# A change to a kernel

A Trainium2 kernel in raw Bass. Each change is traced through the code before it is run; then its result is given, and at the end why.

## The inputs

From the reference program:

~~~python
D_MODEL = 1024
BATCH = 1
SEQ = 256
DEPTH = 1
CHUNK = 64
SB_HEAD_DIM = 64
SB_HEADS = 4
SB_WIDTH = SB_HEADS * SB_HEAD_DIM
Q_BLOCK = 128
SUB = 32
POOL_WINDOWS = (2, 4, 8, 16)
POOL_GROUPS = len(POOL_WINDOWS)
POOL_WIDTH = D_MODEL - SB_WIDTH
POOL_GROUP_DIM = POOL_WIDTH // POOL_GROUPS
N_BRANCHES = 2
IN_WIDTH = 3 * SB_WIDTH + POOL_WIDTH + N_BRANCHES * D_MODEL
N_EXPERTS = 32
TOP_K = 4
D_EXPERT = D_MODEL
SWIGLU_LIMIT = 7.0
SWIGLU_ALPHA = 1.702
EXPERT_BLOCK = 256
NORM_EPS = 1e-6
kernel_name = "hybrid_stickbreak_pool_moe_encoder"
_drawn_inputs = setup_inputs
def setup_inputs(seed: int = 0) -> dict:
    key = jax.random.key(seed)
    ks = jax.random.split(key, 24)
    L, D = DEPTH, D_MODEL
    def nrm(k, shape, scale):
        return jax.random.normal(k, shape, jnp.float32) * scale
    return {
        "x": nrm(ks[0], (BATCH, SEQ, D), 1.0),
        "c": nrm(ks[1], (BATCH, D), 1.0),
        "ada_w": nrm(ks[2], (L, D, 6 * D), 0.5 * D ** -0.5),
        "ada_b": nrm(ks[3], (L, 6 * D), 0.01),
        "pre1_g": 1.0 + nrm(ks[4], (L, D), 0.05),
        "post1_g": 1.0 + nrm(ks[5], (L, D), 0.05),
        "pre2_g": 1.0 + nrm(ks[6], (L, D), 0.05),
        "post2_g": 1.0 + nrm(ks[7], (L, D), 0.05),
        "w_in": nrm(ks[8], (L, D, IN_WIDTH), D ** -0.5),
        "pool_w": nrm(ks[9], (L, POOL_GROUPS, POOL_GROUP_DIM, POOL_GROUP_DIM), POOL_GROUP_DIM ** -0.5),
        "pool_b": nrm(ks[10], (L, POOL_GROUPS, POOL_GROUP_DIM), 0.01),
        "pool_scale": 1.0 + nrm(ks[11], (L, POOL_GROUPS, POOL_GROUP_DIM), 0.1),
        "w_br_attn": nrm(ks[12], (L, SB_WIDTH, D), SB_WIDTH ** -0.5),
        "w_br_pool": nrm(ks[13], (L, POOL_WIDTH, D), POOL_WIDTH ** -0.5),
        "w_out": nrm(ks[14], (L, D, D), D ** -0.5),
        "router_w": nrm(ks[15], (L, D, N_EXPERTS), D ** -0.5),
        "router_b": nrm(ks[16], (L, N_EXPERTS), 0.01),
        "w_gu": nrm(ks[17], (L, N_EXPERTS, D, 2 * D_EXPERT), D ** -0.5),
        "b_gu": nrm(ks[18], (L, N_EXPERTS, 2 * D_EXPERT), 0.01),
        "w_dn": nrm(ks[19], (L, N_EXPERTS, D_EXPERT, D), D_EXPERT ** -0.5),
        "b_dn": nrm(ks[20], (L, N_EXPERTS, D), 0.01),
    }
def setup_inputs(seed=0):
    import zlib
    import numpy as np
    out = dict(_drawn_inputs(seed))
    spreads = {}
    factors = {'post2_g': 4.141, 'pool_b': 2.732, 'b_gu': 8.0, 'b_dn': 8.0}
    for name, (base, spread) in spreads.items():
        noise = np.random.default_rng([zlib.crc32(name.encode()), seed]).standard_normal(out[name].shape)
        drawn = base * np.exp(spread * noise) if base else spread * noise
        out[name] = __import__('jax').numpy.asarray(drawn.astype(out[name].dtype))
    for name, factor in factors.items():
        out[name] = (out[name] * factor).astype(out[name].dtype)
    return out
~~~

## The kernel

This version passes the check below. Parts that the changes do not touch are left out, as marked.

~~~python
import concourse.bass as bass
from concourse import mybir
from contextlib import ExitStack
import math
P = 128
SEQ, D = 256, 1024
TT = SEQ // P
DB = D // P
BANK = 512
HEADS, HD = 4, 64
ATTN_W = HEADS * HD
POOL_W = D - ATTN_W
# ... lines 13 to 16 left out
EXPERTS, TOP_K = 32, 4
F = D
CAP = 64
# ... lines 20 to 40 left out
SLOTS = RING + LATE + EXTRA
# ... lines 42 to 49 left out
UNITS = GU_UNITS + DN_UNITS
assert UNITS == RING + LATE
ROUND = SLOTS // math.gcd(UNITS, SLOTS)
# ... lines 53 to 62 left out
def build(nc, x, c, ada_w, ada_b, pre1_g, post1_g, pre2_g, post2_g, w_in, pool_w, pool_b, pool_scale,
# ... lines 64 to 68 left out
    AX = mybir.AxisListType
    ctx = ExitStack()
    with ctx:
# ... lines 72 to 85 left out
        x_sb = sb("x_sb", [P, TT, D])
        hT = sb("hT", [P, DB, SEQ])
        vu = sb("vu", [P, TT, D])
        merged = sb("merged", [P, TT, D])
        area = sb("area", [P, 4096])
        area2 = sb("area2", [P, 3 * 1536])
        area3 = sb("area3", [P, 6 * SEQ + PB * GROUP])
        spread = sb("spread", [P, D])
        bgu_sb = sb("bgu_sb", [3 * EXPERTS, 2 * F])
        bdn_sb = sb("bdn_sb", [EXPERTS, D])
        rw_sb = sb("rw_sb", [P, DB, EXPERTS])
        rb_sb = sb("rb_sb", [1, EXPERTS])
        modrow = sb("modrow", [P, BANK])
# ... lines 99 to 102 left out
        stat = sb("stat", [P, 16])
# ... lines 104 to 106 left out
        top_f = sb("top_f", [P, TT, TOP_K])
        top_e = sb("top_e", [P, TT, TOP_K])
        top_g = sb("top_g", [P, TT, TOP_K])
# ... lines 110 to 112 left out
        gate = sb("gate", [P, TT, EXPERTS])
        rank = sb("rank", [P, TT, EXPERTS])
# ... lines 115 to 117 left out
        def k(name):
            a, b = CONSTS[name]
            if a >= bands_end:
                a, b = a + SLOT_W - N_BANDS, b + SLOT_W - N_BANDS
            return const[:, a:b]
# ... lines 123 to 125 left out
        ident, ones = k("ident"), k("ones")
        band0 = k("band0").rearrange("p (g t) -> p g t", t=SEQ)
        band1 = k("band1").rearrange("p (g t) -> p g t", t=P)
        slot = k("slot").rearrange("p (c s) -> p c s", s=P)
        gates = area[:, :].rearrange("p (t n) -> p t n", t=TT)
# ... lines 131 to 144 left out
        poolT = area2[:, 1536:3072].rearrange("p (b t) -> p b t", t=SEQ)
        prod = area2[:, 3072:3072 + 1024].rearrange("p (a n) -> p a n", a=2)
        diag = area2[:, 0:1024].rearrange("p (b n) -> p b n", n=P)
        junk = area2[:, 3072:4096]
        tail = area2[:, 1024:3072].rearrange("p (t n) -> p t n", t=TT)
        h2T = vu.rearrange("p t n -> p (t n)").rearrange("p (b t) -> p b t", t=SEQ)
        yspread, yacc = vu, merged
        hot = area[:, 0:256].rearrange("p (t r e) -> p t r e", t=TT, r=TOP_K)
        hotg = area[:, 256:512].rearrange("p (t r e) -> p t r e", t=TT, r=TOP_K)
        pick = area[:, 0:128].rearrange("p (t s) -> p t s", t=TT)
        pickg = area[:, 128:384].rearrange("p (t s) -> p t s", t=TT)
        xg = area[:, 384:896].rearrange("p (b s) -> p b s", s=CAP)
        xg_m = area[:, 896:1408].rearrange("p (b s) -> p b s", s=CAP)
        g_min, g_sig = area[:, 1408:1920], area[:, 1920:2432]
        u_clip, g_act, act_sb = area[:, 2432:2944], area[:, 2944:3456], area[:, 3456:3968]
        actT = area2[:, 3072:3584].rearrange("p (j s) -> p j s", s=P)
        ye = area2[:, 3584:4096]
        pickT = area2[:, 4096:4352]
        gateT = area2[0:EXPERTS, 4352:4608]
        esel = area[0:3 * EXPERTS, 3968:3968 + CAP // 2].bitcast(bf16)
# ... lines 165 to 170 stand in the diff
        bgu_in, bgu_rounded, bgu_rest = sem("bgu_in"), sem("bgu_rounded"), sem("bgu_rest")
        unit_in = [sem(f"unit_in{i}") for i in range(SLOTS)]
        unit_used = sem("unit_used")
        ada_weighed = sem("ada_weighed")
# ... lines 175 to 178 left out
        names = ("rows_turned", "cols_ready", "csig_ready", "cact_ready", "squares_ready", "var_ready",
                 "std_ready", "rstd_ready", "xhat_ready", "x_turned", "modrow_ready",
                 "modcol_done", "mod_ready", "h_low_ready", "q_done", "qk_ready", "in_done", "vu_ready",
                 "gates_ready", "z_done", "sp_part", "sp_ready", "sp_masked", "loga_done", "a_ready",
# ... lines 183 to 195 stand in the diff
        block = ctx.enter_context(nc.Block())
        def slot_of(u):
            return ring[:, u % RING, :]
        def part_of(p):
# ... lines 200 to 205 left out
        def expert_units(first, count, rnd, r):
            for j in range(first, first + count):
                at, in_mixer = place((UNITS * r + j) % SLOTS)
                yield at, 16 * (in_mixer + (UNITS * r + j) // SLOTS + 1) + 16 * TURNS * rnd
# ... lines 210 to 213 left out
        def used(engine, name, i):
# ... lines 215 to 217 left out
            else:
                engine.wait_ge(unit_used, DIRECT_UNITS.index(u) + 1)
# ... lines 220 to 242 left out
        def _(sp):
            sp.dma_start(const[:, 0:CONST_FIRST], consts[:, 0:CONST_FIRST]).then_inc(const_in, 16)
            sp.dma_start(x_sb[:, :, :], x[0].rearrange("(t p) n -> p t n", p=P)).then_inc(x_in, 16)
# ... lines 246 to 248 left out
            for u, (name, i) in enumerate(MIX_UNITS):
                dst = slot_of(u)
                if name.startswith("ada"):
                    j = int(name[3])
                    src = ada_v[:, i, j * 2 * D:(j + 1) * 2 * D]
                elif name == "w_in":
                    n, half = i // 2, i % 2
                    dst = dst.rearrange("p (k n) -> p k n", n=BANK)
                    src = win_v[:, 4 * half:4 * half + 4, n * BANK:(n + 1) * BANK]
                else:
                    w = {"br_attn": w_br_attn, "br_pool": w_br_pool, "w_out": w_out}[name]
                    dst = dst.rearrange("p (k n) -> p k n", n=D)
# ... lines 261 to 263 left out
            def expert(rnd, r, used_before):
                e = ROUND * rnd + r
# ... lines 266 to 275 left out
            def free_at_first(n):
# ... lines 277 to 283 left out
                elif n == SLOTS - 1:
                    sp.wait_ge(s["logit_done"], 1)
                elif n >= SLOTS:
                    free_again(n)
            def free_again(n):
                sp.wait_ge(unit_used, N_DIRECT + 1 - SLOTS + n)
# ... lines 290 to 299 left out
        def _(pe):
            mm = nc.tensor.matmul
# ... lines 302 to 308 left out
            def project_split(name, i, bank, n_k):
                for half, whi, wlo in parts_of(name, i):
                    kk = 2 * i + half
# ... lines 312 to 321 left out
            def ada_rows(j, bank):
                for kk in range(DB):
# ... lines 324 to 328 left out
                    last.then_inc(unit_used, 1)
            def ada_summed(j, bank):
# ... lines 331 to 334 left out
                last.then_inc(s["ada_done"], 1)
# ... lines 336 to 341 left out
            def spread_over(n, bank):
                pe.wait_ge(s["diag_ready"], n)
                for h in range(2):
                    last = mm(ps[:, bank + h, :], ones, diag[:, 4 * h:4 * h + 4, :], start=True, stop=True)
                last.then_inc(s["spread_done"], 1)
# ... lines 347 to 359 left out
            for half in range(2):
                for q, whi, wlo in parts_of("w_in", half):
                    pe.wait_ge(act_lo_ready, 2 * half + q + 1)
                    for k2 in range(2):
                        kk = 4 * half + 2 * q + k2
# ... lines 365 to 372 left out
            def in_block(n):
                for half in range(2):
                    for q, whi, wlo in parts_of("w_in", 2 * n + half):
                        for t in range(TT):
                            at = slice(t * P, (t + 1) * P)
                            o = ps[:, 2 * ((n - 1) % 2) + t, :]
                            for k2 in range(2):
                                kk = 4 * half + 2 * q + k2
# ... lines 381 to 415 left out
            for head in range(HEADS):
# ... lines 417 to 419 left out
                last = mm(o[:, P:SEQ], vu[:, 1, head * HD:(head + 1) * HD], a1[:, par, b, :], start=False, stop=True,
                          skip_group_check=True)
            last.then_inc(s["o_done"], 1)
            for b in range(PB):
                for g in range(len(WINDOWS)):
# ... lines 425 to 428 left out
                    mm(o, vu[:, 0, ATTN_W + lo:ATTN_W + hi], band0[:, g, :], start=True, stop=True)
                    last = mm(o[:, P:SEQ], vu[:, 1, ATTN_W + lo:ATTN_W + hi], band1[:, g, :], start=False, stop=True,
# ... lines 431 to 443 left out
            for g in (0, 2, 1, 3):
                if g == 1:
                    pe.wait_ge(s["even_done"], 1)
                for ob, olo, ohi in parts(g):
                    d0 = ob * P + olo - g * GROUP
                    ins = parts(g)
                    for n, (ib, ilo, ihi) in enumerate(ins):
                        last = mm(ps[olo:ohi, 5 + ob // 2, (ob % 2) * SEQ:(ob % 2 + 1) * SEQ],
# ... lines 452 to 460 left out
            w = slot_of(unit_of("br_attn", 0)).rearrange("p (k n) -> p k n", n=D)
            for t in range(TT):
                for h in range(2):
                    for b in range(2):
                        last = mm(ps[:, 2 * t + h, :], attnT[:, b, t * P:(t + 1) * P],
                                  w[:, b, h * BANK:(h + 1) * BANK], start=(b == 0), stop=(b == 1))
                    if (t, h) != (1, 1):
                        last.then_inc(s["brA_done"], 1)
            last.then_inc(unit_used, 1)
# ... lines 470 to 476 left out
            for t in range(TT):
                pe.wait_ge(s["brP_ready"], 4)
                for b in range(DB):
                    last = nc.tensor.transpose(mT_ps[:, b, t * P:(t + 1) * P], merged[:, t, b * P:(b + 1) * P], ident)
# ... lines 481 to 487 left out
            spread_over(1, 6)
# ... lines 489 to 491 left out
            pe.wait_ge(router_in, 32)
            for kk in range(DB):
                mm(ps[:, 4, 0:EXPERTS], diag[:, kk, :], rw_sb[:, kk, :], start=(kk == 0), stop=False)
# ... lines 495 to 513 stand in the diff
            last.then_inc(s["count_done"], 1)
            mm(ps[:, 3, 0:EXPERTS], k("before"), mask[:, 0, :], start=True, stop=True)
            mm(ps[:, 3, EXPERTS:2 * EXPERTS], k("before"), mask[:, 1, :], start=True, stop=False)
            mm(ps[:, 3, EXPERTS:2 * EXPERTS], ones, mask[:, 0, :], start=False, stop=True)\
                .then_inc(s["rank_done"], 1)
            pe.wait_ge(s["nchunk_ready"], 1)
            mm(ps[0:1, 5, 0:EXPERTS + 1], nchunk[:, 0:1], k("before_e")[0:EXPERTS, :], start=True, stop=True)
            mm(ps[0:1, 5, EXPERTS + 1:2 * EXPERTS + 1], nchunk[:, 0:1], ident[0:EXPERTS, 0:EXPERTS],
               start=True, stop=True).then_inc(s["base_done"], 1)
            def output_bias():
                pe.wait_ge(s["spread_ready"], 2)
                pe.wait_ge(s["gate_ready"], 1)
                for t in range(TT):
                    last = nc.tensor.transpose(ps[0:EXPERTS, 4, t * P:(t + 1) * P], gate[:, t, :], ident)
# ... lines 528 to 530 left out
                for t in range(TT):
                    for h in range(2):
                        last = mm(ps[:, TURN + 2 * t + h, :], gateT[:, t * P:(t + 1) * P],
                                  bdn_sb[:, h * BANK:(h + 1) * BANK], start=True, stop=True)
                last.then_inc(s["bias_done"], 1)
            def gather(g):
                pe.wait_ge(m["pick_ready"], g + 1)
                for b in range(DB):
                    for t in range(TT):
                        last = mm(ps[:, GATHER, b * CAP:(b + 1) * CAP], x_sb[:, t, b * P:(b + 1) * P],
# ... lines 541 to 558 stand in the diff
                    last = nc.tensor.transpose(ps[:, TURN, j * P:(j + 1) * P], act_sb[:, j * P:(j + 1) * P], ident)
# ... lines 560 to 565 stand in the diff
                    at, count = arrivals[fb // 2]
                    if fb % 2 == 0:
                        pe.wait_ge(unit_in[at], count)
                    w = slot_at(at).rearrange("p (k n) -> p k n", n=D)
                    lhs = actT[:, fb % 4, (fb // 4) * CAP:(fb // 4 + 1) * CAP]
                    for h in range(2):
                        last = mm(ps[CAP * h:CAP * h + CAP, DOWN, :], lhs, w[:, fb % 2, h * BANK:(h + 1) * BANK],
                                  start=(fb == 0), stop=(fb == DB - 1))
                        if release and fb and fb % 2 == 0 and h == 0:
# ... lines 575 to 593 stand in the diff
                        if not first:
                            scatter(g)
                        turn_pick(g)
                last.then_inc(m["gu_done"], 1)
            def chunk(g, of, of_before, last, last_before):
                gather(g)
                down(g, *of_before, last_before)
# ... lines 601 to 606 stand in the diff
                e, of, of_before = ROUND * rnd + r, (rnd, r), (rnd, r - 1) if r else (rnd - 1, ROUND - 1)
                def start(b0, last):
                    if isinstance(e, int) and e == 0:
                        first_chunk(last)
                    else:
                        chunk(b0, of, of_before, last, True)
                n = pe.value_load(base[0:1, bass.ds(e + EXPERTS + 1, 1)], min_val=1, max_val=CHUNKS)
                b0 = pe.value_load(base[0:1, bass.ds(e, 1)], min_val=0, max_val=MAX_CHUNKS)
                with pe.If(n > 1):
# ... lines 616 to 619 left out
                    final = pe.value_load(base[0:1, bass.ds(e + 2 * EXPERTS + 1, 1)], min_val=1,
# ... lines 621 to 624 left out
            pe.wait_ge(s["base_ready"], 2)
            for r in range(ROUND):
                expert(0, r)
            with pe.Fori(1, EXPERTS // ROUND) as rnd:
# ... lines 629 to 636 stand in the diff
            steps = [0]
            def link(ins):
                steps[0] += 1
                ins.then_inc(s["act_step"], 1)
                act.wait_ge(s["act_step"], steps[0])
# ... lines 642 to 650 left out
            def load_table(func):
                tables[0] += 1
                A(unread[:, tables[0]:tables[0] + 1], ident[:, 0:1], func)
# ... lines 654 to 663 left out
            def square_sums(src, at, done):
                for t in range(TT):
                    link(A(junk, src[:, t, :], ACT.Square, accum_out=stat[:, at + t:at + t + 1]))
                nc.scalar.activation(stat[:, 12:13], stat[:, at:at + 1], ACT.Copy).then_inc(s[done], 1)
            def std(n, at):
                act.wait_ge(s["var_ready"], n)
                A(stat[:, at:at + TT], stat[:, at:at + TT], ACT.Sqrt).then_inc(s["std_ready"], 1)
            def normed(n, at, src, dst, done):
                act.wait_ge(s["rstd_ready"], n)
                for t in range(TT):
                    A(dst[:, t, :], src[:, t, :], ACT.Copy, scale=stat[:, at + t:at + t + 1]).then_inc(s[done], 1)
# ... lines 675 to 677 left out
            square_sums(x_sb, 0, "squares_ready")
            std(1, 0)
            normed(1, 0, x_sb, xhat, "xhat_ready")
            act.wait_ge(s["cols_ready"], 1)
            A(csig[:, :], col("c"), ACT.Sigmoid).then_inc(s["csig_ready"], 1)
            def split_hi(*which):
                for p in which:
# ... lines 685 to 688 left out
                    A(w_hi[:, p % PAIRS, :], raw, ACT.Copy).then_inc(hi_ready, 1)
                    if p % 2:
                        weigh(u + 1)
            def weigh(u):
                while u < N_MIX and u not in SPLIT_UNITS:
                    if u in POOL_UNITS:
# ... lines 695 to 698 left out
                        A(ada_sum[1 + n // DB] if n % DB == 0 else slot_of(u), slot_of(u), ACT.Copy,
# ... lines 700 to 704 left out
            for b in range(4, DB):
                last = A(hT[:, b, :], xT_ps[:, b, :], ACT.Identity, scale=fac[:, 0, b:b + 1], bias=mod[:, b:b + 1])
            link(last)
            for c2 in range(4):
                if c2 < 2:
                    act.wait_ge(s["h_low_ready"], c2 + 1)
                A(act_hi[:, 2 * c2:2 * c2 + 2, :], hT[:, 2 * c2:2 * c2 + 2, :], ACT.Copy).then_inc(act_hi_ready, 1)
# ... lines 712 to 714 left out
            for n, scale in ((0, HD ** -0.5), (1, 1.0)):
# ... lines 716 to 719 left out
                A(qkT[:, 2 * n:2 * n + 2, :], ps[:, 4 + 2 * n:6 + 2 * n, 0:SEQ], ACT.Copy, scale=scale)\
# ... lines 721 to 726 left out
            A(e0v, z0, ACT.Abs).then_inc(s["act_step"], 1)
            A(e1v, z1, ACT.Abs).then_inc(s["act_step"], 1)
            steps[0] += 2
            act.wait_ge(s["act_step"], steps[0])
            for p, func, scale, bias in ((14, ACT.Exp, -1.0, 0.0), (15, ACT.Ln, 1.0, 1.0)):
                split_hi(p)
                link(A(area2[:, 1536:3072], area2[:, 1536:3072], func, scale=scale, bias=bias))
            A(stat[:, 13:14], stat[:, 0:1], ACT.Copy).then_inc(s["sp_part"], 1)
            def gate_block(n):
                for t in range(TT):
                    in_block_done(act, n, t)
                    A(gates[:, t, (n - 3) * BANK:(n - 2) * BANK], ps[:, 2 * ((n - 1) % 2) + t, :], ACT.Sigmoid)\
# ... lines 739 to 745 left out
            A(a0, z0.rearrange("p a (b q) -> p a b q", b=2), ACT.Exp).then_inc(s["a_ready"], 1)
            A(a1, z1.rearrange("p a (b q) -> p a b q", b=2), ACT.Exp).then_inc(s["a_ready"], 1)
# ... lines 748 to 751 left out
            A(attnT, ps[:, 4, :].rearrange("p (b t) -> p b t", t=SEQ), ACT.Copy)\
# ... lines 753 to 757 left out
            A(act_hi[:, 0:PB, :], poolT, ACT.Copy).then_inc(act_hi_ready, 1)
            split_hi(*range(31, 37))
            act.wait_ge(s["ada_done"], 2)
            A(modrow[:, :], ps[:, 1, :], ACT.Copy).then_inc(s["modrow_ready"], 1)
            act.wait_ge(s["m_turned"], 1)
            for n in range(4):
                A(act_hi[:, 2 * n:2 * n + 2, :], ps[:, 4 + n, :].rearrange("p (b t) -> p b t", t=SEQ), ACT.Copy)\
                    .then_inc(act_hi_ready, 1)
            def round_bias(first, rests):
                ge(act, bgu_rest, rests)
                at = slice(EXPERTS * first, 3 * EXPERTS if first != 1 else 2 * EXPERTS)
                A(bgu_parts[at], bgu_sb[at, :], ACT.Copy).then_inc(bgu_rounded, 1)
# ... lines 770 to 778 left out
            A(junk, y_ps[:, 0, :], ACT.Square, accum_out=stat[:, 2:3]).then_inc(s["y0_squared"], 1)
            act.wait_ge(s["y1_spread"], 1)
            act.wait_ge(s["y0_squared"], 1)
            link(A(junk, y_ps[:, 1, :], ACT.Square, accum_out=stat[:, 3:4]))
            A(stat[:, 12:13], stat[:, 2:3], ACT.Copy).then_inc(s["squares_ready"], 1)
            std(2, 2)
            for t in range(TT):
                act.wait_ge(s["x1_ready"], t + 1)
# ... lines 787 to 794 stand in the diff
                .then_inc(s["spread_ready"], 1)
            act.wait_ge(s["logit_ready"], 1)
            A(top_e[:, :, :], top_f[:, :, :], ACT.Exp).then_inc(s["exp_ready"], 1)
            round_bias(2, 3)
            load_table(ACT.Sigmoid)
            def back(g, end=False):
                act.wait_ge(m["gmin_ready"], g)
                A(g_sig, g_min, ACT.Sigmoid, scale=ALPHA).then_inc(m["sig_ready"], 1)
                act.wait_ge(m["turned"], g)
                A(actT, ps[:, TURN, :].rearrange("p (j s) -> p j s", s=P), ACT.Copy).then_inc(m["actT_ready"], 1)
                if end:
                    load_table(ACT.Sqrt)
                act.wait_ge(m["down_done"], g)
                A(ye, ps[:, DOWN, :], ACT.Copy).then_inc(m["ye_ready"], 1)
            def front(g):
                act.wait_ge(m["pick_turned"], g + 1)
                A(pickT, ps[:, DOWN, 0:2 * P], ACT.Copy).then_inc(m["pickT_ready"], 1)
            act.wait_ge(s["base_ready"], 2)
            def more_chunks(e):
                b0 = act.value_load(base[0:1, bass.ds(e, 1)], min_val=0, max_val=MAX_CHUNKS)
                n = act.value_load(base[0:1, bass.ds(e + EXPERTS + 1, 1)], min_val=1, max_val=CHUNKS)
# ... lines 816 to 821 left out
            A(gateT[:, :], ps[0:EXPERTS, 4, 0:SEQ], ACT.Copy).then_inc(s["gateT_ready"], 1)
            act.wait_ge(s["bias_done"], 1)
            A(yacc[:, :, :], ps[:, TURN:8, :].rearrange("p (t h) n -> p t (h n)", t=TT), ACT.Copy)\
                .then_inc(m["acc_ready"], 1)
            more_chunks(0)
            with act.Fori(1, EXPERTS) as e:
                b0 = act.value_load(base[0:1, bass.ds(e, 1)], min_val=1, max_val=MAX_CHUNKS)
                back(b0)
                front(b0)
                more_chunks(e)
            n = act.value_load(base[0:1, EXPERTS:EXPERTS + 1], min_val=EXPERTS, max_val=MAX_CHUNKS)
            back(n, end=True)
            for t in range(TT):
                act.wait_ge(s["ysum_ready"], t + 1)
                link(A(junk, yacc[:, t, :], ACT.Square, accum_out=stat[:, 6 + t:7 + t]))
            A(stat[:, 12:13], stat[:, 6:7], ACT.Copy).then_inc(s["squares_ready"], 1)
            std(4, 6)
        @block.gpsimd
        def _(pool):
            def causal(tile, width, done):
                nc.gpsimd.affine_select(out=tile, in_=tile, compare_op=ALU.is_gt, fill=0.0, base=0,
                                        pattern=[[0, 2], [0, 2], [1, width]], channel_multiplier=-1).then_inc(done, 1)
            def add(units):
                for n in units:
# ... lines 846 to 851 left out
                    nc.gpsimd.tensor_tensor(total, total, slot_of(POOL_UNITS[n]), ALU.add).then_inc(ada_added, 1)
            add(range(0, BEFORE_MASKS[0]))
# ... lines 854 to 856 left out
            add(range(*BEFORE_MASKS))
# ... lines 858 to 860 left out
            add(range(BEFORE_MASKS[1], 2 * DB))
            def bias_rest(copy, rounded):
                pool.wait_ge(bgu_rounded, rounded)
                at = slice(EXPERTS * copy, EXPERTS * (copy + 1))
                nc.gpsimd.tensor_tensor(bgu_sb[at, :], bgu_sb[at, :], bgu_parts[at], ALU.subtract)\
# ... lines 866 to 870 left out
        def _(dve):
            V = nc.vector
            steps = [0]
            def link(ins):
                steps[0] += 1
                ins.then_inc(s["dve_step"], 1)
                dve.wait_ge(s["dve_step"], steps[0])
            def variance(n, at):
                dve.wait_ge(s["squares_ready"], n)
                V.tensor_scalar(stat[:, at:at + TT], stat[:, at:at + TT], 1.0 / D, EPS, ALU.mult, ALU.add)\
                    .then_inc(s["var_ready"], 1)
            def rstd(n, at, done=True):
                dve.wait_ge(s["std_ready"], n)
                ins = V.reciprocal(stat[:, at:at + TT], stat[:, at:at + TT])
                if done:
                    ins.then_inc(s["rstd_ready"], 1)
                else:
                    link(ins)
            def over(ap, n):
                return ap.unsqueeze(2).broadcast_to([ap.shape[0], ap.shape[1], n])
# ... lines 891 to 896 left out
            V.tensor_tensor(cact[:, :, :], over(col("c"), 32), over(csig[:, :], 32), ALU.mult)\
                .then_inc(s["cact_ready"], 1)
            def mod_rows(j, bank):
                if j == 0:
                    used(dve, "ada0", DB - 1)
                else:
                    dve.wait_ge(s["ada_done"], 1)
                V.tensor_copy(modrow[:, :], ps[:, bank, :]).then_inc(s["modrow_ready"], 1)
            def mod_cols(j, bank):
                dve.wait_ge(s["modcol_done"], j + 1)
                link(V.tensor_tensor(mod[:, 16 * j:16 * j + 16], ps[:, bank, 0:16], col("ada_b", 16 * j, 16 * j + 16),
                                     ALU.add))
            def factor(f, at, gain, plus):
                return V.scalar_tensor_tensor(out=fac[:, f, :], in0=mod[:, at:at + DB], scalar=plus, in1=col(gain),
                                              op0=ALU.add, op1=ALU.mult)
# ... lines 912 to 923 left out
            V.tensor_copy(stat[:, 14:15], stat[:, 0:1]).then_inc(s["mod_ready"], 1)
# ... lines 925 to 937 left out
            for n in (1, 2):
                for t in range(TT):
                    in_block_done(dve, n, t)
                    V.tensor_copy(vu[:, t, (n - 1) * BANK:n * BANK], ps[:, 2 * (n - 1) + t, :])\
# ... lines 942 to 945 left out
            V.scalar_tensor_tensor(out=area2[:, 0:1024].rearrange("p (a n) -> p a n", a=2), in0=z0, scalar=0.0,
                                   in1=e0.rearrange("p (a n) -> p a n", a=2), op0=ALU.max, op1=ALU.add)\
                .then_inc(s["sp_ready"], 1)
            V.scalar_tensor_tensor(out=area2[:, 1024:1536].rearrange("p (a n) -> p a n", a=2), in0=z1, scalar=0.0,
                                   in1=e1.rearrange("p (a n) -> p a n", a=2), op0=ALU.max, op1=ALU.add)\
# ... lines 951 to 956 left out
            for b in range(PB):
                last = V.tensor_scalar(poolT[:, b, :], ps[:, 5 + b // 2, (b % 2) * SEQ:(b % 2 + 1) * SEQ],
                                       col("pool_b", b, b + 1), col("pool_scale", b, b + 1), ALU.add, ALU.mult)
# ... lines 960 to 964 left out
            for t in range(TT):
                for h in range(2):
                    branch_done(dve, s["brA_done"], "br_attn", 0, t, h)
                    V.tensor_tensor(merged[:, t, h * BANK:(h + 1) * BANK], ps[:, 2 * t + h, :],
                                    gates[:, t, h * BANK:(h + 1) * BANK], ALU.mult).then_inc(s["brA_ready"], 1)
            split_lo(32, 33)
            for t in range(TT):
                for h in range(2):
                    branch_done(dve, s["brP_done"], "br_pool", 2, t, h)
                    link(V.tensor_tensor(prod[:, h, :], ps[:, 4 + 2 * t + h, :],
                                         gates[:, t, D + h * BANK:D + (h + 1) * BANK], ALU.mult))
                    half = merged[:, t, h * BANK:(h + 1) * BANK]
                    V.tensor_tensor(half, half, prod[:, h, :], ALU.add).then_inc(s["brP_ready"], 1)
            def diagonal(f):
                V.tensor_tensor(diag, ident.unsqueeze(1).broadcast_to([P, DB, P]), over(fac[:, f, :], P), ALU.mult)\
                    .then_inc(s["diag_ready"], 1)
            def spread_read(n, bank):
                dve.wait_ge(s["spread_done"], n)
                ins = V.tensor_copy(spread[:, :].rearrange("p (h n) -> p h n", h=2), ps[:, bank:bank + 2, :])
                ins.then_inc(s["spread_ready"], 1)
# ... lines 985 to 992 left out
            diagonal(1)
# ... lines 994 to 996 left out
            V.tensor_copy(diag, over(mod[:, 3 * DB:4 * DB], P)).then_inc(s["shift_ready"], 1)
            mod_cols(2, 5)
            link(factor(2, 4 * DB, "pre2_g", 1.0))
            link(factor(3, 5 * DB, "post2_g", 0.0))
            split_lo(40)
            dve.wait_ge(s["logit0_done"], 1)
            V.tensor_copy(logit0[:, :], ps[:, 4, 0:EXPERTS]).then_inc(s["logit0_ready"], 1)
# ... lines 1004 to 1009 stand in the diff
            V.tensor_tensor(yspread[:, 1, :], y_ps[:, 1, :], spread[:, :], ALU.mult).then_inc(s["y1_spread"], 1)
            dve.wait_ge(s["y0_squared"], 1)
            link(V.tensor_tensor(yspread[:, 0, :], y_ps[:, 0, :], spread[:, :], ALU.mult))
            variance(2, 2)
            rstd(2, 2, done=False)
            dve.wait_ge(s["y1_spread"], 1)
# ... lines 1016 to 1026 stand in the diff
                                       scalar=stat[:, 4 + t:5 + t], in1=logit0[:, :], op0=ALU.mult, op1=ALU.add)\
                    .then_inc(s["logits_here"], 1)
            for t in range(TT):
                dve.wait_ge(s["logits_here"], t + 1)
                V.max(top_v[:, t, :], logit[:, t, :]).then_inc(s["max_here"], 1)
            for t in range(TT):
                dve.wait_ge(s["max_here"], t + 1)
                last = V.max_index(top_i[:, t, :], top_v[:, t, :], logit[:, t, :])
            link(last)
            link(V.tensor_copy(top_g[:, :, :], top_i[:, :, 0:TOP_K]))
            for t in range(TT):
                last = V.tensor_tensor(hot[:, t], k("expert").unsqueeze(1).broadcast_to([P, TOP_K, EXPERTS]),
                                       over(top_g[:, t, :], EXPERTS), ALU.is_equal)
            link(last)
            for t in range(TT):
                last = V.tensor_reduce(mask[:, t, :], hot[:, t].rearrange("p r e -> p e r"), AX.X, ALU.add)
            last.then_inc(s["mask_ready"], 1)
            for t in range(TT):
                last = V.tensor_scalar(top_f[:, t, :], top_v[:, t, 0:TOP_K], top_v[:, t, 0:1], None, ALU.subtract)
            last.then_inc(s["logit_ready"], 1)
            dve.wait_ge(s["count_done"], 1)
            V.tensor_scalar(nchunk[:, 1:CHUNKS], k("passed")[0:EXPERTS, :], ps[0:EXPERTS, 4, 0:1], 1.0, ALU.is_lt,
                            ALU.add, accum_out=nchunk[:, 0:1]).then_inc(s["nchunk_ready"], 1)
            dve.wait_ge(s["rank_done"], 1)
            dve.wait_ge(s["mask_ready"], 1)
            V.scalar_tensor_tensor(out=rank[:, :, :], in0=ps[:, 3, 0:TT * EXPERTS]
                                   .rearrange("p (t e) -> p t e", t=TT), scalar=1.0, in1=mask[:, :, :],
                                   op0=ALU.add, op1=ALU.mult).then_inc(s["rank_ready"], 1)
            dve.wait_ge(s["base_done"], 1)
# ... lines 1056 to 1089 stand in the diff
                V.tensor_scalar(u_clip, ps[:, UP, :], LIMIT, -LIMIT, ALU.min, ALU.max).then_inc(m["u_ready"], 1)
                dve.wait_ge(m["sig_ready"], g)
                V.tensor_tensor(g_act, g_min, g_sig, ALU.mult).then_inc(m["gact_ready"], 1)
                dve.wait_ge(m["gact_ready"], g)
                dve.wait_ge(m["u_ready"], g)
                V.scalar_tensor_tensor(out=act_sb, in0=u_clip, scalar=1.0, in1=g_act, op0=ALU.add, op1=ALU.mult)\
                    .then_inc(m["act_ready"], 1)
            def affine_gathered(g):
                dve.wait_ge(m["gathered"], g + 1)
                V.tensor_tensor(xg_m, ps[:, GATHER, :].rearrange("p (b s) -> p b s", s=CAP),
                                over(fac[:, 2, :], CAP), ALU.mult).then_inc(m["xgm_ready"], 1)
                dve.wait_ge(m["xgm_ready"], g + 1)
                V.tensor_tensor(xg, xg_m, over(mod[:, 3 * DB:4 * DB], CAP), ALU.add).then_inc(m["xg_ready"], 1)
            def accumulate(g):
                dve.wait_ge(m["scattered"], g)
                dve.wait_ge(m["acc_ready"], g)
                V.tensor_tensor(yacc[:, :, :], yacc[:, :, :],
                                ps[:, TURN:8, :].rearrange("p (t h) n -> p t (h n)", t=TT), ALU.add)\
                    .then_inc(m["acc_ready"], 1)
            def more_chunks(e):
                b0 = dve.value_load(base[0:1, bass.ds(e, 1)], min_val=0, max_val=MAX_CHUNKS)
                n = dve.value_load(base[0:1, bass.ds(e + EXPERTS + 1, 1)], min_val=1, max_val=CHUNKS)
# ... lines 1112 to 1140 stand in the diff
            rstd(4, 6, done=False)
            for t in range(TT):
                V.scalar_tensor_tensor(out=tail[:, t, :], in0=yspread[:, t, :], scalar=stat[:, 6 + t:7 + t],
                                       in1=x_sb[:, t, :], op0=ALU.mult, op1=ALU.add).then_inc(s["out_done"], 1)
_INS = ["x", "c", "ada_w", "ada_b", "pre1_g", "post1_g", "pre2_g", "post2_g", "w_in", "pool_w", "pool_b",
        "pool_scale", "w_br_attn", "w_br_pool", "w_out", "router_w", "router_b", "w_gu", "b_gu", "w_dn", "b_dn"]
def constants(np):
# ... lines 1148 to 1152 left out
    put("ident", row == colm)
# ... lines 1154 to 1164 left out
    put("slot", np.concatenate([CAP * n + 1 + np.arange(P) % CAP for n in range(CHUNKS)])[None, :])
    put("passed", CAP * np.arange(1, CHUNKS)[None, :])
    put("expert", np.arange(EXPERTS)[None, :])
    put("row_of", row % EXPERTS == np.arange(EXPERTS)[None, :])
# ... lines 1169 to 1171 left out
def kernel(**inputs):
# ... lines 1173 to 1184 left out
    args.append(nc.dram_tensor("out_0", (1, SEQ, D), mybir.dt.float32, kind="ExternalOutput").ap())
# ... lines 1186 to 1188 left out
~~~

## The check

Each version is built for the chip and then run in the instruction-level simulator with its race detector on. The run must end, and the outputs must be finite and agree with the reference within bounds. A version can fail by a data race, a semaphore race, a deadlock, NaN or inf, wrong values, a read of memory that it has not written, or a refusal by the build. The simulator fills memory that was never written with NaN and refuses most reads of bytes that still belong to an earlier tile.

## Change 1, to the kernel above

~~~diff
--- before.py
+++ after.py
@@ -165,6 +165,7 @@
         bgu_parts = hT.rearrange("p b t -> p (b t)")[0:3 * EXPERTS, 0:F].bitcast(bf16)
         ps = ctx.enter_context(nc.psum_tensor("ps", [P, 8, BANK], f32))
         xT_ps = ps[:, 0:4, :].rearrange("p k (b t) -> p (k b) t", t=SEQ)
+        x2T_ps = ps[:, 0:4, :].rearrange("p (t k) (b n) -> p t (k b) n", t=TT, n=P)
         GATE, UP, GATHER, DOWN, TURN = range(5)
         const_in, rows_in, x_in, poolw_in, router_in, bias_in = map(
             sem, ("const_in", "rows_in", "x_in", "poolw_in", "router_in", "bias_in"))
@@ -183,13 +184,13 @@
                  "a_masked", "o_done", "attnT_ready", "mix_done", "mixT_ready", "pool_done", "even_done",
                  "poolT_ready", "brA_done", "brA_ready", "brP_done", "brP_ready", "m_turned",
                  "diag_ready", "spread_done", "spread_ready", "x1_ready",
-                 "xn2_ready", "x2_turned", "h2_ready", "logit_done", "logit_ready", "exp_ready",
+                 "xn2_ready", "x2_turned", "h2_ready", "h2b_ready", "logit_done", "logit_ready", "exp_ready",
                  "mask_ready", "gate_ready", "rank_done", "count_done", "nchunk_ready", "base_done",
                  "base_ready", "gateT_done", "gateT_ready", "bias_done", "dve_step",
                  "act_step", "out_done", "rank_ready", "y0_squared", "y1_spread", "shift_ready", "logit0_done",
-                 "logit0_ready", "logits_here", "ada_done", "max_here", "ysum_ready")
+                 "logit0_ready", "logits_here", "ada_done", "half_scattered", "max_here", "ysum_ready")
         s = {n: sem(n) for n in names}
-        names = ("pick_ready", "gathered", "xgm_ready", "xg_ready", "gu_done", "gmin_ready", "sig_ready",
+        names = ("pick_ready", "pickg_ready", "gathered", "xgm_ready", "xg_ready", "gu_done", "gmin_ready", "sig_ready",
                  "u_ready", "gact_ready", "act_ready", "turned", "actT_ready", "down_done", "ye_ready",
                  "pick_turned", "pickT_ready", "scattered", "acc_ready")
         m = {n: sem(n) for n in names}
@@ -495,19 +496,19 @@
             mm(ps[:, 4, 0:EXPERTS], ones[0:1, :], rb_sb[0:1, :], start=False, stop=True)\
                 .then_inc(s["logit0_done"], 1)
             project_split("w_out", 3, 0, DB)
+            pe.wait_ge(s["spread_ready"], 1)
+            spread_over(2, 6)
             for t in range(TT):
                 pe.wait_ge(s["x1_ready"], t + 1)
                 for b in range(DB):
-                    last = nc.tensor.transpose(xT_ps[:, b, t * P:(t + 1) * P], x_sb[:, t, b * P:(b + 1) * P], ident)
-            last.then_inc(s["x2_turned"], 1)
-            pe.wait_ge(s["h2_ready"], 2)
-            for t in range(TT):
+                    last = nc.tensor.transpose(x2T_ps[:, t, b, :], x_sb[:, t, b * P:(b + 1) * P], ident)
+                last.then_inc(s["x2_turned"], 1)
+            for t in range(TT):
+                pe.wait_ge(s["h2_ready"] if t == 0 else s["h2b_ready"], 1)
                 o = ps[:, 5, t * EXPERTS:(t + 1) * EXPERTS]
                 for kk in range(DB):
                     last = mm(o, h2T[:, kk, t * P:(t + 1) * P], rw_sb[:, kk, :], start=(kk == 0), stop=(kk == DB - 1))
             last.then_inc(s["logit_done"], 1)
-            pe.wait_ge(s["spread_ready"], 1)
-            spread_over(2, 6)
             pe.wait_ge(s["mask_ready"], 1)
             for t in range(TT):
                 last = mm(ps[0:EXPERTS, 4, 0:1], mask[:, t, :], ones[:, 0:1], start=(t == 0), stop=(t == 1))
@@ -541,18 +542,26 @@
                                   pick[:, t, :], start=(t == 0), stop=(t == TT - 1))
                 last.then_inc(m["gathered"], 1)
             def turn_pick(g):
+                pe.wait_ge(m["pickg_ready"], g + 1)
                 for t in range(TT):
                     last = nc.tensor.transpose(ps[:, DOWN, t * P:(t + 1) * P], pickg[:, t, :], ident)
                 last.then_inc(m["pick_turned"], 1)
-            def scatter(g):
+            def scatter(g, end=False):
                 ge(pe, m["ye_ready"], g)
                 ge(pe, m["pickT_ready"], g)
                 for t in range(TT):
                     for h in range(2):
                         last = mm(ps[:, TURN + 2 * t + h, :], pickT[CAP * h:CAP * h + CAP, t * P:(t + 1) * P],
                                   ye[CAP * h:CAP * h + CAP, :], start=True, stop=True)
+                    if end and t == 0:
+                        last.then_inc(s["half_scattered"], 1)
                 last.then_inc(m["scattered"], 1)
-            def down(g, rnd, r, release):
+            outs = [(ps[CAP * h:CAP * h + CAP, bank, :], (2 * bank + h) * BANK)
+                    for bank in (GATE, UP) for h in range(2)]
+            def biases():
+                for o, c0 in outs:
+                    mm(o, esel, bgu_parts[:, c0:c0 + BANK], start=True, stop=False)
+            def down(g, rnd, r, release, end=False):
                 pe.wait_ge(m["act_ready"], g)
                 pe.wait_ge(m["acc_ready"], g)
                 for j in range(4):
@@ -560,6 +569,8 @@
                     if release and j == 0:
                         last.then_inc(unit_used, 1)
                 last.then_inc(m["turned"], 1)
+                if not end:
+                    biases()
                 pe.wait_ge(m["actT_ready"], g)
                 arrivals = list(expert_units(GU_UNITS, DN_UNITS, rnd, r))
                 for fb in range(DB):
@@ -575,19 +586,15 @@
                             last.then_inc(unit_used, 1)
                 last.then_inc(m["down_done"], 1)
             def gate_up(g, rnd, r, release, release_before, first=False):
-                outs = [(ps[CAP * h:CAP * h + CAP, bank, :], (2 * bank + h) * BANK)
-                        for bank in (GATE, UP) for h in range(2)]
                 if first:
-                    pe.wait_ge(bgu_rounded, 4)
-                for n, (o, c0) in enumerate(outs):
-                    last = mm(o, esel, bgu_parts[:, c0:c0 + BANK], start=True, stop=False)
-                    if release_before and n == 0:
-                        last.then_inc(unit_used, 1)
+                    biases()
                 pe.wait_ge(m["xg_ready"], g + 1)
                 for kk, (at, count) in enumerate(expert_units(0, GU_UNITS, rnd, r)):
                     pe.wait_ge(unit_in[at], count)
                     for n, (o, c0) in enumerate(outs):
                         last = mm(o, xg[:, kk, :], slot_at(at)[:, c0:c0 + BANK], start=False, stop=(kk == DB - 1))
+                        if release_before and kk == 0 and n == 0:
+                            last.then_inc(unit_used, 1)
                         if release and kk and n == 0:
                             last.then_inc(unit_used, 1)
                     if kk == 1:
@@ -601,6 +608,7 @@
                 gate_up(g, *of, last, last_before)
             def first_chunk(last):
                 gather(0)
+                pe.wait_ge(bgu_rounded, 4)
                 gate_up(0, 0, 0, last, False, first=True)
                 output_bias()
             def expert(rnd, r):
@@ -629,8 +637,8 @@
                 for r in range(ROUND):
                     expert(rnd, r)
             n = pe.value_load(base[0:1, EXPERTS:EXPERTS + 1], min_val=EXPERTS, max_val=MAX_CHUNKS)
-            down(n, EXPERTS // ROUND - 1, ROUND - 1, False)
-            scatter(n)
+            down(n, EXPERTS // ROUND - 1, ROUND - 1, False, end=True)
+            scatter(n, end=True)
         @block.scalar
         def _(act):
             A = nc.scalar.activation
@@ -787,8 +795,8 @@
                 link(A(junk, x_sb[:, t, :], ACT.Square, accum_out=stat[:, 4 + t:5 + t]))
             A(stat[:, 12:13], stat[:, 4:5], ACT.Copy).then_inc(s["squares_ready"], 1)
             std(3, 4)
-            act.wait_ge(s["x2_turned"], 1)
-            A(h2T[:, 4:8, :], xT_ps[:, 4:8, :], ACT.Copy).then_inc(s["h2_ready"], 1)
+            act.wait_ge(s["x2_turned"], 2)
+            A(h2T[:, :, P:], x2T_ps[:, 1], ACT.Copy).then_inc(s["h2b_ready"], 1)
             load_table(ACT.Exp)
             act.wait_ge(s["spread_done"], 2)
             A(spread[:, :].rearrange("p (h n) -> p h n", h=2), ps[:, 6:8, :], ACT.Copy)\
@@ -1004,6 +1012,7 @@
             split_lo(41)
             dve.wait_ge(s["logit0_ready"], 1)
             link(V.tensor_tensor(rw_sb[:, :, :], rw_sb[:, :, :], over(fac[:, 2, :], EXPERTS), ALU.mult))
+            diagonal(3)
             y_ps = ps[:, 0:4, :].rearrange("p (t h) n -> p t (h n)", t=TT)
             dve.wait_ge(s["spread_ready"], 1)
             used(dve, "w_out", 3)
@@ -1016,11 +1025,11 @@
             for t in range(TT):
                 V.scalar_tensor_tensor(out=x_sb[:, t, :], in0=yspread[:, t, :], scalar=stat[:, 2 + t:3 + t],
                                        in1=x_sb[:, t, :], op0=ALU.mult, op1=ALU.add).then_inc(s["x1_ready"], 1)
+            dve.wait_ge(s["x1_ready"], TT)
+            dve.wait_ge(s["x2_turned"], 1)
+            V.tensor_copy(h2T[:, :, 0:P], x2T_ps[:, 0]).then_inc(s["h2_ready"], 1)
             variance(3, 4)
-            dve.wait_ge(s["x2_turned"], 1)
-            V.tensor_copy(h2T[:, 0:4, :], xT_ps[:, 0:4, :]).then_inc(s["h2_ready"], 1)
             rstd(3, 4, done=False)
-            diagonal(3)
             dve.wait_ge(s["logit_done"], 1)
             for t in range(TT):
                 V.scalar_tensor_tensor(out=logit[:, t, :], in0=ps[:, 5, t * EXPERTS:(t + 1) * EXPERTS],
@@ -1056,34 +1065,24 @@
             V.tensor_copy(base[:, 0:2 * EXPERTS + 1], ps[0:1, 5, 0:2 * EXPERTS + 1]).then_inc(s["base_ready"], 1)
             V.tensor_scalar(base[:, 2 * EXPERTS + 1:3 * EXPERTS + 1], ps[0:1, 5, 1:EXPERTS + 1], -1.0, None, ALU.add)\
                 .then_inc(s["base_ready"], 1)
-            dve.wait_ge(s["exp_ready"], 1)
-            for t in range(TT):
-                last = V.tensor_reduce(stat[:, 8 + t:9 + t], top_e[:, t, :], AX.X, ALU.add)
-            link(last)
-            link(V.reciprocal(stat[:, 8:8 + TT], stat[:, 8:8 + TT]))
-            for t in range(TT):
-                last = V.tensor_scalar(top_e[:, t, :], top_e[:, t, :], stat[:, 8 + t:9 + t], None, ALU.mult)
-            link(last)
-            for t in range(TT):
-                last = V.tensor_tensor(hotg[:, t], hot[:, t], over(top_e[:, t, :], EXPERTS), ALU.mult)
-            link(last)
-            for t in range(TT):
-                last = V.tensor_reduce(gate[:, t, :], hotg[:, t].rearrange("p r e -> p e r"), AX.X, ALU.add)
-            last.then_inc(s["gate_ready"], 1)
             dve.wait_ge(s["rank_ready"], 1)
             dve.wait_ge(s["base_ready"], 2)
-            dve.wait_ge(s["gate_ready"], 1)
             def picks(g, e, c):
                 ge(dve, m["pick_turned"], g)
                 for t in range(TT):
-                    r = rank[:, t, bass.ds(e, 1)]
-                    V.tensor_scalar(pick[:, t, :], slot[:, bass.ds(c, 1), 0:CAP].rearrange("p o s -> p (o s)"),
-                                    r, stat[:, 4 + t:5 + t], ALU.is_equal, ALU.mult)
+                    last = V.tensor_scalar(pick[:, t, :], slot[:, bass.ds(c, 1), 0:CAP]
+                                           .rearrange("p o s -> p (o s)"), rank[:, t, bass.ds(e, 1)],
+                                           stat[:, 4 + t:5 + t], ALU.is_equal, ALU.mult)
                     if t == 0:
-                        V.tensor_copy(esel, k("row_of")[0:3 * EXPERTS, bass.ds(e, 1)].broadcast_to([3 * EXPERTS, CAP]))
+                        V.tensor_copy(esel, k("row_of")[0:3 * EXPERTS, bass.ds(e, 1)]
+                                      .broadcast_to([3 * EXPERTS, CAP]))
+                last.then_inc(m["pick_ready"], 1)
+            def gated_picks(e, c):
+                for t in range(TT):
                     last = V.tensor_scalar(pickg[:, t, :], slot[:, bass.ds(c, 1), :].rearrange("p o s -> p (o s)"),
-                                           r, gate[:, t, bass.ds(e, 1)], ALU.is_equal, ALU.mult)
-                last.then_inc(m["pick_ready"], 1)
+                                           rank[:, t, bass.ds(e, 1)], gate[:, t, bass.ds(e, 1)],
+                                           ALU.is_equal, ALU.mult)
+                last.then_inc(m["pickg_ready"], 1)
             def activate(g):
                 dve.wait_ge(m["gu_done"], g)
                 V.tensor_scalar(g_min, ps[:, GATE, :], LIMIT, None, ALU.min).then_inc(m["gmin_ready"], 1)
@@ -1112,29 +1111,49 @@
                 with dve.If(n > 1):
                     with dve.Fori(1, n) as c:
                         picks(b0 + c, e, c)
+                        gated_picks(e, c)
                         activate(b0 + c)
                         affine_gathered(b0 + c)
                         accumulate(b0 + c)
             picks(0, 0, 0)
+            dve.wait_ge(s["exp_ready"], 1)
+            for t in range(TT):
+                last = V.tensor_reduce(stat[:, 8 + t:9 + t], top_e[:, t, :], AX.X, ALU.add)
+            link(last)
+            link(V.reciprocal(stat[:, 8:8 + TT], stat[:, 8:8 + TT]))
+            for t in range(TT):
+                last = V.tensor_scalar(top_e[:, t, :], top_e[:, t, :], stat[:, 8 + t:9 + t], None, ALU.mult)
+            link(last)
+            for t in range(TT):
+                last = V.tensor_tensor(hotg[:, t], hot[:, t], over(top_e[:, t, :], EXPERTS), ALU.mult)
+            link(last)
+            for t in range(TT):
+                last = V.tensor_reduce(gate[:, t, :], hotg[:, t].rearrange("p r e -> p e r"), AX.X, ALU.add)
+            last.then_inc(s["gate_ready"], 1)
+            dve.wait_ge(s["gate_ready"], 1)
+            gated_picks(0, 0)
             affine_gathered(0)
             more_chunks(0)
             with dve.Fori(1, EXPERTS) as e:
                 b0 = dve.value_load(base[0:1, bass.ds(e, 1)], min_val=1, max_val=MAX_CHUNKS)
                 picks(b0, e, 0)
+                gated_picks(e, 0)
                 activate(b0)
                 affine_gathered(b0)
                 accumulate(b0)
                 more_chunks(e)
             n = dve.value_load(base[0:1, EXPERTS:EXPERTS + 1], min_val=EXPERTS, max_val=MAX_CHUNKS)
             activate(n)
-            dve.wait_ge(m["scattered"], n)
             dve.wait_ge(m["acc_ready"], n)
-            for t in range(TT):
+            dve.wait_ge(s["spread_ready"], 2)
+            for t in range(TT):
+                if t == 0:
+                    dve.wait_ge(s["half_scattered"], 1)
+                else:
+                    dve.wait_ge(m["scattered"], n)
                 V.tensor_tensor(yacc[:, t, :], yacc[:, t, :],
                                 ps[:, TURN + 2 * t:TURN + 2 * t + 2, :].rearrange("p h n -> p (h n)"), ALU.add)\
                     .then_inc(s["ysum_ready"], 1)
-            dve.wait_ge(s["spread_ready"], 2)
-            for t in range(TT):
                 dve.wait_ge(s["ysum_ready"], t + 1)
                 link(V.tensor_tensor(yspread[:, t, :], yacc[:, t, :], spread[:, :], ALU.mult))
             variance(4, 6)
~~~

### Trace

1. Hunks in diff order.
 - `x2T_ps` views banks 0-3 with token half t in banks 2t, 2t+1. New semaphores: `h2b_ready`, `half_scattered`, `pickg_ready`.
 - PE: `spread_over(2, 6)` moves ahead of the transposes; transposes go to `x2T_ps` with one `x2_turned` per half; logits wait per half.
 - PE: `turn_pick` waits `pickg_ready`; `scatter` gains `half_scattered`; the bias matmuls move into `biases()`, called from `down`; one `unit_used` increment moves later; the `bgu_rounded` wait moves to `first_chunk`.
 - ACT: copies token half 1 to `h2T`.
 - DVE: `diagonal(3)` comes earlier, and half 0 of `h2T` is copied before `variance(3, 4)`.
 - DVE: the gate arithmetic moves from before `picks` to after `picks(0, 0, 0)`; `picks` splits into `picks` and `gated_picks`; the tail interleaves sum and spread.

2. `x2T_ps` shape: "p (t k) (b n) -> p t (k b) n" gives t=2, k=2, b=4, n=128. Column block 7 of t=1 is bank 3, columns 384-511, so indices stay inside. Does PE overwrite `y_ps` before its readers finish? `x1_ready` 1 follows the DVE products out of `y_ps`, and it follows `y1_spread` and `y0_squared`; ACT's square of bank pair 1 writes stat[3], which `variance(2, 2)` consumes through `squares_ready` before x1. Banks 0-3 are free by then. DVE reads banks 0-1 while PE writes banks 2-3, which are different banks. That closes.

3. `h2T` and `yspread` are both `vu`. Would the early copy of half 0 destroy `yspread[:, 1]` while x1 for t=1 still needs it? `dve.wait_ge(s["x1_ready"], TT)` stands ahead of the copy. ACT's copy waits `x2_turned` 2, which needs `x1_ready` 2. The two copies write disjoint token columns, and each logit group waits for its own half (`h2_ready` 1, `h2b_ready` 1). Closed.

4. `diagonal(3)` rewrites `diag`, which PE read in the logit0 products. DVE waited `logit0_done` before copying `logit0`, so those reads ended. `fac[:, 3, :]` came through `link(factor(3, ...))`. PE waits `spread_ready` 1 before reusing banks 6-7, and inside `spread_over` waits `diag_ready` 2, which `diagonal(1)` and `diagonal(3)` supply. ACT rewrites `spread` only after `x2_turned` 2, past both DVE uses of it. No cycle: DVE issues `diagonal(3)` before it waits for `w_out`.

5. `biases()` in `down(g)` writes GATE and UP, banks 0 and 1. Is DVE still reading them for the preceding chunk? `down` first waits `act_ready` g, which follows `u_ready` and `gact_ready` g, so both reads are finished. Its `esel` must be chunk g's: `chunk` runs `gather(g)` first, which waits `pick_ready` g+1, and that increment is on an instruction after the `esel` copy. In the other direction `picks(g)` waits `pick_turned` g, and `turn_pick(g-1)` stands in `gate_up(g-1)`, after the biases of g-1 on PE. The Trainium skill's TensorE page says matmuls complete in program order, so this holds. For g=0 the biases come from `gate_up(..., first=True)`, behind `bgu_rounded` 4.

6. `pickg_ready`: g=0 needs 1, from `gated_picks(0, 0)`; each later chunk, extra ones included, calls `gated_picks` once, so the count is g+1. The buffer is protected by the `pick_turned` wait in `picks`. `unit_used`: the moved increment still follows the down reads on the same queue and still precedes the `kk` 1 increment. At the end `half_scattered` reaches 1 once; the t=0 sum reads banks 4-5 while PE writes 6-7.

7. Next the moved gate block. The old order was `hotg`, `gate`, then `picks`. The new order is `picks(0, 0, 0)`, then
 `last = V.tensor_tensor(hotg[:, t], hot[:, t], over(top_e[:, t, :], EXPERTS), ALU.mult)`.
 Who owns the bytes of `hot` by then? The views are
 `hot = area[:, 0:256]`, shaped t=2, r=4, e=32, so `hot[:, 0]` is columns 0-127 and `hot[:, 1]` is 128-255;
 `pick = area[:, 0:128]`, shaped t=2, s=64, so `pick[:, 0]` is 0-63 and `pick[:, 1]` is 64-127.
 `picks(0, 0, 0)` therefore covers all of `hot[:, 0]`. `hot` is filled only once, by the `is_equal` against `k("expert")` well before, and nothing printed refills it.

8. Does an ordering make this a race instead? Writer and later reader are both on DVE. Between them stand `link(last)` after the `top_e` sums, the link on the reciprocal and another after the scaling. Each waits for a DVE instruction issued after the pick writes, and the DRAIN section of the skill's VectorE page says that a semaphore or one intervening op makes the read fresh. So the read is ordered and takes the pick values. PE's `gather(0)` only reads `pick`, and `hotg` goes to 256-511, away from it. `hotg` overlaps `xg` at 384-511, but `affine_gathered(0)` writes that later, behind the `gate_ready` wait. `pickg` at 128-383 is also written after that wait. No race arises.

9. Values by hand, tokens 0-127. Row r=0 of `hot[:, 0]` now holds pick t=0 slots 0-31, r=1 slots 32-63, r=2 and r=3 pick t=1's. For partition p, `pick[p, t, s]` is the token's rstd where its rank for expert 0 equals s+1, otherwise 0. A token not routed to expert 0 has rank 0, and slots begin at 1, so its row is all zero. With 4 of 32 experts chosen, most of these rows are zero, and the others carry rstd times a softmax weight in a column equal to a slot number modulo 32, unrelated to the chosen expert. So `gate[:, 0, :]` is mostly zero and otherwise misplaced. `hot[:, 1]` at 128-255 survives, so tokens 128-255 keep correct gates.

10. Consequence: `gated_picks` uses `gate[:, 0, e]` for every expert, and `output_bias` transposes the same `gate`. The MoE sum of most tokens 0-127 becomes 0. `variance(4, 6)` adds EPS, so sqrt and reciprocal stay finite and 0 times that is 0; the output reduces to x1 without its expert term. `mask` and `rank` were computed before, so the chunk counts are unaffected and the run ends.

11. Weighing: the transpose split, early biases and new semaphores are ordered by the lines quoted. The overwritten `hot[:, 0]` is certain on every schedule, raises no race and no NaN, and removes or misplaces the expert contribution for half the sequence. The forecast is finite wrong values.

Verdict before the run: it gives wrong values (chance of passing: 4 in 100).

### Result

The version failed with a data race.

~~~text
RaceCondition: Single-core race (core 0)
WRITE(area2) without proper synchronization with prior op READ(area2) which is PE instruction #3338, but this WRITE is only synchronized with PE instructions through #3337.
Prior Instruction I-5214 :  PE Matmult out=[dt.float32@ps_set+3072:[[4096, 128], [1, 512]]] in=[dt.float32@area2_set+3584:[[4608, 64], [1, 512]], dt.float32@area2_set+4224:[[4608, 64], [1, 128]]] start_tensor_calc=True stop_tensor_calc=True tile_size=(64, 128) tile_position=(0, 0) 
Current Instruction I-5619 : ACT Activation wait:S[ysum_ready]>=1 out=[dt.float32@area2_set+3072:[[4608, 128], [1, 1024]], dt.float32@stat_set+6:[[16, 128], [1, 1]]] in=[dt.float32@merged_set:[[2048, 128], [1, 1024]], 0, 1, 0] func=ActivationFunctionType.Square  update:S[act_step]++1
~~~

## Trying a fix

ACT's final Square waits only for `ysum_ready` 1 and writes `junk`, columns 3072-4095 of `area2`. PE matmul #3338 reads `ye` at 3584 and `pickT` at 4224 for bank 6: it is `scatter`'s t=1, h=0 product. The added `half_scattered` increment on #3337 lets the first sum, and so the Square, precede that read; formerly `scattered` n ordered both. The Square needs bytes that PE no longer reads. Columns 1408-2431 of `area`, `g_min` and `g_sig`, are dead after `activate(n)` and keep the split tail; waiting for `scattered` would serialise it. The moved gate block has the ownership slip that steps 7 and 9 found: `picks(0, 0, 0)` overwrites `hot[:, 0]`. Placing `hot` at 1408-1663 keeps it until the first `activate`.

~~~diff
--- before.py
+++ after.py
@@ -150,5 +150,5 @@
         h2T = vu.rearrange("p t n -> p (t n)").rearrange("p (b t) -> p b t", t=SEQ)
         yspread, yacc = vu, merged
-        hot = area[:, 0:256].rearrange("p (t r e) -> p t r e", t=TT, r=TOP_K)
+        hot = area[:, 1408:1664].rearrange("p (t r e) -> p t r e", t=TT, r=TOP_K)
         hotg = area[:, 256:512].rearrange("p (t r e) -> p t r e", t=TT, r=TOP_K)
         pick = area[:, 0:128].rearrange("p (t s) -> p t s", t=TT)
@@ -842,5 +842,5 @@
             for t in range(TT):
                 act.wait_ge(s["ysum_ready"], t + 1)
-                link(A(junk, yacc[:, t, :], ACT.Square, accum_out=stat[:, 6 + t:7 + t]))
+                link(A(area[:, 1408:2432], yacc[:, t, :], ACT.Square, accum_out=stat[:, 6 + t:7 + t]))
             A(stat[:, 12:13], stat[:, 6:7], ACT.Copy).then_inc(s["squares_ready"], 1)
             std(4, 6)
~~~

The last Square no longer touches `area2`, and `ysum_ready` 1 comes after DVE's final reads of `g_min` and `g_sig`; the link keeps the two Squares apart. `hot` now survives the first picks, and DVE writes `g_min` over it only after `gate` is formed. No count changes and no space is added. The remaining risk is a left-out view that still uses these columns of `area` during routing, or a fault in the unrun last lines; both look unlikely. Chance of passing: 90 in 100.

The patched version passed the check.

The run confirms that the two moved placements together pass; it was not run on a chip. Neither hunk was tested alone, so the run does not prove that `hot` needed its move. The patch cures the overlap by giving the last Square bytes that PE does not read, and adds no wait. It gives up neither the split tail nor the early picks. The forecast left open left-out views of `area`; no failure from one showed.

## Why change 1 failed

The rule comes from the message: a write needs an order after every earlier read of its bytes, and an order after the PE instruction just before the read is not enough. In the old tail `dve.wait_ge(m["scattered"], n)` preceded both sums, so every scatter matmul had ended before the first Square.

The second fault needs another rule. Tensor views over the same columns of `area` have one owner at a time, and order on one engine does not bring back a value that a later write replaced. The old code formed `gate` before the first `picks`, so `hot` was dead by then.

On a chip the bytes of `ye` are likewise unordered, and the Trainium skill's architecture page calls unsynced access a real hazard. Whether the remaining matmuls would finish first is not run, so harm there is unclear.

The trace in hindsight. Step 6 went wrong. It closed the new semaphore with "the t=0 sum reads banks 4-5 while PE writes 6-7". That checks PSUM only, for the DVE add. It left out what the `ysum_ready` chain releases next. Following `act.wait_ge(s["ysum_ready"], t + 1)` to `link(A(junk, yacc[:, t, :], ACT.Square` and comparing `junk` with `ye` would have shown the race. Step 11 repeated the error by calling the new semaphores ordered.

The overwrite of `hot[:, 0]` that steps 7 and 9 describe stands in the printed code, and the patched version no longer has it. The wrong values forecast from it were not shown by a run, since the race error was the result given.

To carry over. When a wait for a whole group of matmuls is split into halves, follow the earlier semaphore through every engine it now releases, and compare each write there, discarded scratch outputs included, with the SBUF operands the second half still reads.
